# A change to a kernel

A Trainium2 kernel in raw Bass. Each change is traced through the code before it is run; then its result is given, and at the end why.

## The inputs

From the reference program:

~~~python
D_MODEL = 1024
BATCH = 1
SEQ = 256
DEPTH = 2
N_BRANCH = 4
HEAD_DIM = 64
BRANCH_WIDTH = D_MODEL // N_BRANCH
N_HEADS = BRANCH_WIDTH // HEAD_DIM
NORM_EPS = 1e-6
RW_DECAY_LORA = 64
RW_AAA_LORA = 64
RW_GATE_LORA = 128
RW_DECAY_SCALE = 0.606531
RW_LN_EPS = 64e-5
SB_BLOCK = 128
RET_CHUNK = 128
RET_GN_EPS = 1e-5
ROPE_BASE = 10000.0
CONV_WIDTH = 31
CONV_LN_EPS = 1e-5
D_FF = 2816
N_EXPERTS = 8
TOP_K = 2
D_FF_EXPERT = 1408
MOE_BLOCK = 256
RW_IN = 3 * BRANCH_WIDTH + RW_DECAY_LORA + RW_AAA_LORA + RW_GATE_LORA
SB_IN = 3 * BRANCH_WIDTH
RET_IN = 4 * BRANCH_WIDTH
CONV_IN = 2 * BRANCH_WIDTH
N_IN = RW_IN + SB_IN + RET_IN + CONV_IN
MIX_SPLITS = [RW_IN, RW_IN + SB_IN, RW_IN + SB_IN + RET_IN]
RW_SPLITS = [BRANCH_WIDTH, 2 * BRANCH_WIDTH, 3 * BRANCH_WIDTH,
             3 * BRANCH_WIDTH + RW_DECAY_LORA, 3 * BRANCH_WIDTH + RW_DECAY_LORA + RW_AAA_LORA]
RMS_EPS = 1e-6
ROPE_THETA = 500000.0
SSD_HEAD_DIM = 64
SSD_D_INNER = D_MODEL
SSD_GROUPS = 4
def setup_inputs(seed=0):
    out = dict(first_inputs(seed))
    for name, value in second_inputs(seed + 1).items():
        if name != "x":
            out[name + "_2"] = value
    return out
def setup_inputs(seed=0):
    import zlib
    import numpy as np
    out = dict(_drawn_inputs(seed))
    spreads = {}
    factors = {'rw_k_k': 3.319,
     'rw_ln_b': 8.0,
     'sb_q_norm': 2.706,
     'conv_b': 6.321,
     'conv_ln_b': 8.0,
     'even_conv_b_2': 6.727,
     'even_q_norm_2': 8.0,
     'even_k_norm_2': 8.0,
     'odd_norm_w_2': 6.285,
     'odd_q_norm_2': 8.0,
     'odd_k_norm_2': 8.0}
    for name, (base, spread) in spreads.items():
        noise = np.random.default_rng([zlib.crc32(name.encode()), seed]).standard_normal(out[name].shape)
        drawn = base * np.exp(spread * noise) if base else spread * noise
        out[name] = jnp.asarray(drawn.astype(out[name].dtype))
    for name, factor in factors.items():
        out[name] = (out[name] * factor).astype(out[name].dtype)
    return out
~~~

## The kernel

This version passes the check below. Parts that the changes do not touch are left out, as marked.

~~~python
import concourse.bass as bass
from concourse import mybir
from contextlib import ExitStack
from collections import namedtuple
import numpy as np
F = mybir.dt.float32
U32 = mybir.dt.uint32
I32 = mybir.dt.int32
R = mybir.dt.float32r
ALU = mybir.AluOpType
ACT = mybir.ActivationFunctionType
AX = mybir.AxisListType
# ... lines 13 to 133 left out
def loads(w):
# ... lines 135 to 196 left out
    cols("og", W, 3072, 4096)
    for k in range(4):
        piece("oo.2", k, w["odd_w_out_2"][0][256 * k:256 * k + 256, :])
# ... lines 200 to 209 left out
    def on(self, *name):
        engine, value = ("PE", 1) if self.known is None else self.known[name]
        return self.sems[engine], value
# ... lines 213 to 217 left out
    def wait_ge(self, sem, n):
        return self
# ... lines 220 to 223 left out
def build(nc, w, cst, par, xT, outT):
    ctx = ExitStack()
    with ctx:
# ... lines 227 to 238 left out
        ring_lo = nc.alloc_sbuf_tensor_at("s_ring_lo", [128, RAW * SLOT], R, offset=ring_at)
        h_at = nc.sbuf_base
        Hh_, Hl_, wh_ = (sb(k, n, dt=R) for k, n in (("Hh", 2048), ("Hl", 2048), ("wh", PARTS * SLOT)))
# ... lines 242 to 245 left out
        Z_ = nc.alloc_sbuf_tensor_at("s_arena_r", [128, ARENA], R, offset=base)
        B = [ctx.enter_context(nc.psum_tensor(f"b{i}", [128, 512], F)) for i in range(8)]
        LOADS, li = loads(w)
# ... lines 249 to 256 left out
        def on(*name):
            return counts[0].on(*name)
# ... lines 259 to 275 left out
        def two_parts(ar, *shape):
            return ar(*shape, dt=R), ar(*shape, dt=R)
# ... lines 278 to 303 left out
        def in_place(ar, *shape):
            at = ar.at
            return ar(*shape), Arena(at)(*shape, dt=R)
# ... lines 307 to 464 left out
        Gm, Ym, AR = rw(2, 4, 256), rw(2, 4, 64), rw(2, 4, 2, 64)
# ... lines 466 to 916 left out
        def rwkv_pe(e, l):
# ... lines 918 to 957 left out
            for q in range(4):
                o = 64 * (q % 2)
                for h2 in range(2):
# ... lines 961 to 965 left out
                    for hh in range(2):
                        h = 2 * h2 + hh
                        for s_, z in ((0, bz), (1, kz)):
                            a0 = 256 * hh + 128 * s_
                            last = mm(e, b[o:o + 64, a0:a0 + 128], z[:, h % 2, h // 2, 64 * q:64 * q + 64], AR[:, h // 2, q, :, :], True)
# ... lines 971 to 992 left out
            for q in range(4):
# ... lines 994 to 1001 left out
                if q:
                    e.wait_ge(*on("y", l, q - 1))
                    for i in range(2):
                        last = mm(e, b6[hs, 128 * i:128 * i + 128], AR[:, i, q, 0, :], St[:, i, :], True)
# ... lines 1006 to 1013 left out
                for i in range(2):
                    if q:
                        mm(e, b6[:, 256 + 64 * i:320 + 64 * i], St[:, i, :], AR[:, i, q, 1, :], True)
# ... lines 1017 to 1086 left out
        def rwkv_dve(e, l):
# ... lines 1088 to 1146 left out
            for i in range(2):
                e.tensor_tensor(AR[:, i, :, 0, :], ch(kk)[:, i], ch(Pm)[:, i], MUL).then_inc(*up("V"))
                e.tensor_tensor(AR[:, i, :, 1, :], ch(r)[:, i], ch(Pp)[:, i], MUL).then_inc(*up("V", "AR", l, i))
# ... lines 1150 to 1220 left out
        def walk(plan, reciprocals=False, **steps):
            steps["."] = steps.pop("bulk")
            for letter in plan:
                if letter == "R":
# ... lines 1225 to 1331 left out
        m_P = [ma(2, 256, dt=R) for _ in range(2)]
        m_PT = [[ma(T, dt=R) for _ in range(2)] for _ in range(3)]
        m_tok = [ma(2, 1024, dt=R) for _ in range(2)]
# ... lines 1335 to 1861 left out
                    else:
                        ts(e, un, raw[:, j, :], pc(key), None, MUL).then_inc(*up("V", "unturned", name, s))
                if s:
                    tmp, tm2, un = tmps[s - 1]
                    e.wait_ge(*on("turn", name, s - 1))
                    e.tensor_tensor(tm2, banks2[(s - 1) % 2][:, T:2 * T], c({"even": "spe", "odd": "sp"}[name]), MUL).then_inc(*up("V"))
                    e.wait_ge(*on("cos part", name, s - 1))
                    e.wait_ge(*now("V"))
                    e.tensor_tensor(raw[:, tiles[s - 1][0], :], tmp, tm2, ADD).then_inc(*up("V", "turned", name, s - 1))
                yield
        def turn_pool(e, name, tiles, tmps):
            for s in range(len(tiles) + 1):
                if s:
                    tmp, tm2, un = tmps[s - 1]
                    if s >= 3:
                        e.wait_ge(*on("turned", name, s - 3))
                    e.wait_ge(*on("unturned", name, s - 1))
                    pool_free(e)
                    e.tensor_tensor(tmp, un, c({"even": "cpe", "odd": "cp"}[name]), MUL).then_inc(*up("G", "cos part", name, s - 1))
        Case = namedtuple("Case", "after banks parts sums blocks vals out gate part")
        Buffers = namedtuple("Buffers", "v t d m")
        def attend_buffers(ar, n, groups):
            return Buffers([[ar(n) for _ in range(2)] for _ in range(2)], [[ar(n) for _ in range(2)] for _ in range(2)],
                           [[[ar(128) for _ in range(groups)] for _ in range(2)] for _ in range(2)], [ar(3, 2, groups) for _ in range(2)])
        def attend_pe(e, name, cases, z):
            for t in range(len(cases) + 2):
                if t < len(cases):
                    case = cases[t]
                    for a in case.after:
                        e.wait_ge(*on(*a))
                    if t >= 3:
                        e.wait_ge(*on("attended", name, t - 3))
                    if name == "oo" and t >= 2:
                        e.wait_ge(*on("weights by key", name, t - 2, 1))
                    for at, n, qs, keys, _, _ in case.parts:
                        for hh in range(2):
                            last = mm(e, case.banks[hh][:, at:at + n], qs(hh), keys(hh), True)
                    last.then_inc(*up("PE", "scores", name, t))
                if 1 <= t <= len(cases):
                    case = cases[t - 1]
                    for hh in range(2):
                        e.wait_ge(*on("diagonal", name, t - 1, hh))
                        for j, k in enumerate(case.blocks):
                            last = mm(e, case.banks[hh][:, 128 * j:128 * j + 128], z.v[(t - 1) % 2][hh][:, 128 * j:128 * j + 128],
                                      z.d[(t - 1) % 2][hh][k], True)
                        last.then_inc(*up("PE", "weights turned", name, t - 1, hh))
                if t >= 2:
                    case = cases[t - 2]
                    if name == "eo" and t == 2:
                        for z_ in v_in:
                            e.wait_ge(z_, 16 * 8 * 3)
                    if name == "oo" and t == 2:
                        e.wait_ge(*on("out", li["ov", 3], 1))
                    for hh in range(2):
                        e.wait_ge(*on("weights by key", name, t - 2, hh))
                    for n, (val, at, w_, to) in enumerate(case.vals):
                        for hh in range(2):
                            last = mm(e, case.banks[0][HALVES[hh], to:to + w_], val(hh), z.t[t % 2][hh][:, at:at + w_], n == 0)
                    last.then_inc(*up("PE", "values", name, t - 2))
                yield
        def attend_dve(e, name, cases, z):
            for t in range(len(cases) + 2):
                if t >= 3 and cases[t - 3].part is not None:
                    attend_rest(e, name, cases[t - 3])
                if t < len(cases):
                    case, m = cases[t], z.m[t % 2]
                    e.wait_ge(*on("scores", name, t))
                    for hh in range(2):
                        v = z.v[t % 2][hh]
                        if t >= 2:
                            e.wait_ge(*on("weights turned", name, t - 2, hh))
                        for at, n, _, _, f_, mask in case.parts:
                            stt(e, v[:, at:at + n], case.banks[hh][:, at:at + n], f_(hh), mask, MUL, ADD).then_inc(*up("V"))
                        e.wait_ge(*now("V"))
                        for k, (at, n) in enumerate(case.sums):
                            last = e.tensor_reduce(m[:, 0, hh, k:k + 1], v[:, at:at + n], AX.X, MIN)
                            last.then_inc(*(up("V", "top", name, t, hh) if k == len(case.sums) - 1 else up("V")))
                if t >= 2:
                    case = cases[t - 2]
                    o = case.banks[0][:, 0:max(to + w_ for _, _, w_, to in case.vals)]
                    e.wait_ge(*on("values", name, t - 2))
                    if case.gate.shape != o.shape:
                        o = o.rearrange("p (a m) -> p a m", a=2)
                    stt(e, case.out, o, 0.5, case.gate, MUL, MUL).then_inc(*up("V", "attended", name, t - 2))
                yield
                if t < len(cases):
                    m = z.m[t % 2]
                    for hh in range(2):
                        e.wait_ge(*on("weights", name, t, hh))
                        e.reciprocal(m[:, 2, hh, :], m[:, 1, hh, :]).then_inc(*up("V", "one over sum", name, t, hh))
                    yield
            attend_rest(e, name, cases[-1])
        def attend_rest(e, name, case):
            j, hi, (whole, lo) = case.part
            e.wait_ge(*on("hid hi", name, j))
            e.tensor_tensor(lo, whole, hi.bitcast(F), SUB).then_inc(*up("V", "hid lo", name, j))
        def attend_act(e, name, cases, z):
            for t in range(len(cases) + 2):
                if t < len(cases):
                    case, m = cases[t], z.m[t % 2]
                    for hh in range(2):
                        v = z.v[t % 2][hh]
                        e.wait_ge(*on("top", name, t, hh))
                        for k, (at, n) in enumerate(case.sums):
                            last = exp(e, v[:, at:at + n], v[:, at:at + n], scale=-1.0, bias=m[:, 0, hh, k:k + 1], accum_out=m[:, 1, hh, k:k + 1])
                            last.then_inc(*(up("A", "weights", name, t, hh) if k == len(case.sums) - 1 else up("A")))
                if 1 <= t <= len(cases):
                    n = 128 * len(cases[t - 1].blocks)
                    if t >= 3:
                        e.wait_ge(*on("values", name, t - 3))
                    for hh in range(2):
                        e.wait_ge(*on("weights turned", name, t - 1, hh))
                        copy(e, z.t[(t - 1) % 2][hh][:, 0:n], cases[t - 1].banks[hh][:, 0:n]).then_inc(*up("A", "weights by key", name, t - 1, hh))
                if t < len(cases):
                    if name == "oo":
                        yield
                    for hh in range(2):
                        e.wait_ge(*on("one over sum", name, t, hh))
                        if t >= 2:
                            e.wait_ge(*on("weights turned", name, t - 2, hh))
                        for k in range(len(cases[t].sums)):
                            last = copy(e, z.d[t % 2][hh][k], ident, scale=z.m[t % 2][:, 2, hh, k:k + 1])
                            last.then_inc(*(up("A", "diagonal", name, t, hh) if k == len(cases[t].sums) - 1 else up("A")))
                if t >= 2 and cases[t - 2].part is not None:
                    j, hi, (whole, _) = cases[t - 2].part
                    e.wait_ge(*on("attended", name, t - 2))
                    copy(e, hi, whole).then_inc(*up("A", "hid hi", name, j))
                yield
        def out_pe(e, name, part, nt, banks):
            for j in range(nt // 2):
                down_pe(e, name, part, j, nt, j == 0, banks)
                yield
        def out_act(e, name, nt):
            for j in range(nt // 2):
                rounds(e, li[f"{name}.2", j])
                yield
        def out_dve(e, name, nt):
            for j in range(nt // 2):
                rests(e, li[f"{name}.2", j])
                yield
        ea = Arena(0)
        y_lo, xbc, zs = Arena(0)(8, T, dt=R), ea(16, T), ea(8, T)
        dtT, dtm, cs = ea(T, p=16), ea(T, p=16), ea(T, p=16)
        tokd, nA = ea(2, 2, 16), ea(1, p=16)
        e_at = ea.at
        xd, cbm = ea(2, 1024), ea(384)
        e_u = [ea(384) for _ in range(2)]
        second = Arena(8 * T, ea.at)
        e_raw, e_v, e_g, (e_oT, e_oTlo) = ea(24, T), ea(2, 1536), ea(4, T), in_place(ea, 4, T)
        y_hi = Arena(ea.at)(8, T, dt=R)
        e_tmps = [tuple(ea(T) for _ in range(3)) for _ in range(2)]
        e_gt = ea(2, T)
        e_vn = [ea(2, T), e_gt]
        e_gt2 = Arena(e_at + 2048 + 384)(2, T)
        pa = Arena(e_at, e_at + 2048 + 384)
        e_pad = [pa(2, T + 3) for _ in range(2)]
        e_acc = [pa(2, T) for _ in range(2)]
        cw, cbi = pa(16, 4), pa(16)
        e_sq = [e_oT[:, 0:2, :], e_oT[:, 2:4, :]]
        e_z = attend_buffers(second, 512, 1)
        e_oThi = second(4, T, dt=R)
        e_tiles = []
        for hp in range(4):
            e_tiles += [(4 * g + hp, "eqn", False) for g in range(3)] + [(12 + 4 * g + hp, "ekn", True) for g in range(3)]
        e_tmps = [e_tmps[s % 2] for s in range(len(e_tiles))]
        dm = c("dil")
# ... lines 2028 to 2106 left out
        def silu_act(e, p, b, tmp):
            rounds(e, p)
            e.wait_ge(*on("used", p))
            if p - 1 in (li["eg", 0], li["og", 0], li["og", 1], li["og", 2]):
# ... lines 2111 to 2285 left out
        EVEN = "." + ".D" * 25 + "Q" + ".Q" * 14 + "AQRQ" * 5 + "ARYARYARY" + "OYAOA" + "OOOO"
# ... lines 2287 to 2290 left out
        def even_pe(e):
# ... lines 2292 to 2303 left out
            walk(EVEN, bulk=dil_pe(e), D=ssd_pe(e), Q=turn_pe(e, "even", e_tiles, (B[3], B[7]), e_tmps, 24),
# ... lines 2305 to 2337 left out
                    j = u - 1
                    e.wait_ge(*on("tap sum", j))
                    e.activation(xbc[:, 2 * j:2 * j + 2, :], e_acc[j % 2], ACT.Tanh).then_inc(*up("A", "tap tanh", j))
            walk(EVEN, bulk=dil_act(e), D=ssd_act(e), A=attend_act(e, "eo", e_cases, e_z), Y=y_act(e), O=out_act(e, "eo", 12))
            sums_act(e, 5)
        def even_dve(e):
            norm_dve(e, 4, zs)
            ts(e, cw, pcs("ecw").rearrange("p (a b) -> p a b", a=16), 0.5, None, MUL).then_inc(*up("V"))
            ts(e, cbi, pcs("ecb"), 0.5, None, MUL).then_inc(*up("V", "tap weights"))
            def conv_out(j):
                e.wait_ge(*on("tap tanh", j))
                xo = xbc[:, 2 * j:2 * j + 2, :]
                stt(e, xo, xo, 1.0, e_acc[j % 2], ADD, MUL).then_inc(*up("V", "xbc", j))
            for u in range(13):
                name, j = CONV[u]
                p = li[name, j]
                rests(e, p)
                if (name, j) == ("ez", 0):
                    e.wait_ge(*on("out", li["edt", 0]))
                if name == "exbc":
                    if j:
                        conv_out(j - 1)
                    e.wait_ge(*on("out", p))
                    for t in range(3):
                        if t:
                            e.wait_ge(*now("V"))
                        for i in range(2):
                            f, acc = 2 * j + i, e_acc[j % 2][:, i, :]
                            last = stt(e, acc, e_pad[j % 2][:, i, t:t + T], cw[:, f, t:t + 1], acc, MUL, ADD)
                            last.then_inc(*(up("V", "tap sum", j) if (t, i) == (2, 1) else up("V")))
                elif name == "edt":
                    conv_out(7)
                else:
                    e.wait_ge(*on("silu", p))
                    stt(e, zs[:, 2 * j:2 * j + 2, :], e_gt, 1.0, two(B[u % 8]), ADD, MUL).then_inc(*up("V", "out", p))
                    if j == 0:
                        ts(e, dtT, dtT, pc("edt", 0, 0, 16), None, ADD).then_inc(*up("V", "dt biased"))
                    if j == 2:
                        step_sizes_dve(e)
            e.wait_ge(c2_in, 16)
            walk(EVEN, reciprocals=True, bulk=dil_dve(e), D=ssd_dve(e), Q=turn_dve(e, "even", e_tiles, (B[3], B[7]), e_tmps, e_raw),
                 A=attend_dve(e, "eo", e_cases, e_z), Y=y_dve(e), O=out_dve(e, "eo", 12))
            for j in range(4):
                add_X(e, 5, j, two(e_out[j]), on("used", li["eo.2", 5]))
        def even_pool(e):
            e.wait_ge(*on(*x_done(4, 3)))
            for z in e_pad:
                pool_free(e)
                last = e.memset(z[:, :, 0:3], 0.0)
                last.then_inc(*(up("G", "tap pads") if z is e_pad[1] else up("G")))
            e.wait_ge(c2_in, 16)
            turn_pool(e, "even", e_tiles, e_tmps)
        oa = Arena(0)
        o_raw = oa(16, T)
        o_v, o_g, (o_oT, o_oTlo) = oa(2, 1024), oa(8, T), in_place(oa, 8, T)
        o_sq = [o_oT[:, 0:2, :], o_oT[:, 2:4, :]]
        o_tmps = [tuple(oa(T) for _ in range(3)) for _ in range(2)]
        o_z = attend_buffers(oa, 384, 2)
        o_gt = oa(2, T)
        o_oThi = oa(8, T, dt=R)
        o_rs = factor_view(rt_, 16)
        o_tiles = []
        for hp in range(8):
            o_tiles += [(hp, "oqn", False), (8 + hp, "okn", True)]
        o_tmps = [o_tmps[s % 2] for s in range(len(o_tiles))]
        def odd_case(hp):
            ca = c("ca")
            def part(i, at, mask):
                return (at, 128 * i + 128, lambda hh: o_raw[HALVES[hh], hp, 128 * i:128 * i + 128],
                        lambda hh: o_raw[HALVES[hh], 8 + hp, 0:128 * i + 128], lambda hh: o_rs[:, i, hp, hh:hh + 1], mask)
            def val(blk):
                return lambda hh: o_v[:, blk, 64 * (2 * hp + hh):64 * (2 * hp + hh) + 64]
            f2 = slice(hp - 1, hp + 1)
            after = [("turned", "odd", 2 * hp + 1)]
            if hp == 2:
                after.append(("out", li["ov", 3], 0))
            return Case(after, ((B[0], B[2], B[4])[hp % 3], (B[1], B[3])[hp % 2]),
                        [part(0, 0, ca[:, 128:256]), part(1, 128, ca)], [(0, 128), (128, 256)], [0, 1, 1],
                        [(val(0), 0, 256, 0), (val(1), 256, 128, 128)], o_oT[:, hp, :], o_g[:, hp, :],
                        (hp // 2, o_oThi[:, f2, :], (o_oT[:, f2, :], o_oTlo[:, f2, :])) if hp % 2 else None)
# ... lines 2418 to 2424 stand in the diff
        def odd_free(u):
            name, j = ODDP[u - 1 if ODDP[u][0] == "og" else u - 2]
            return ("out", li[name, j], 1 if ODDP[u][0] == "og" else u % 2) if name == "ov" else ("out", li[name, j])
        def oddp_pe(e):
            for u, (name, j) in enumerate(ODDP):
                p, b = li[name, j], odd_bank(u)
                if u >= 2:
                    e.wait_ge(*on(*odd_free(u)))
                if name == "ov":
                    token(e, p, u % 2, b)
                    yield
                    continue
                if u == 0:
                    first_piece(e, 5, p, b)
                    yield
                else:
                    e.wait_ge(*on("lo", p))
                    column_tile(e, p, b, H, 0)
                    yield
                    column_tile(e, p, b, H, 1).then_inc(*up("PE", "used", p))
                if name == "oqk" and j:
                    qk_sums(e, p - 1, 16, 2 * j - 2, o_sq[(j - 1) % 2])
                if name == "oqk" and j == 7:
                    qk_sums(e, p, 16, 14, o_sq[1])
                yield
        def oddp_act(e):
            for u, (name, j) in enumerate(ODDP):
                p, b = li[name, j], odd_bank(u)
                if name == "ov":
                    if u % 2 == 0:
                        rounds(e, p)
                    e.wait_ge(*on("half" if u % 2 == 0 else "used", p))
                    copy(e, o_v[:, u % 2, 256 * j:256 * j + 256], b[:, 0:256]).then_inc(*up("A", "out", p, u % 2))
                    yield
                    continue
                yield
                if name == "oqk":
                    qk_evac(e, p, j, b, o_raw, o_sq, 2 * j, False)
                else:
                    silu_act(e, p, b, o_gt)
                yield
        def oddp_dve(e):
            for u, (name, j) in enumerate(ODDP):
                p, b = li[name, j], odd_bank(u)
                if name == "ov":
                    if u % 2 == 0:
                        rests(e, p)
                    yield
                    continue
                yield
                if name == "oqk":
                    rests(e, p)
                    if j == 7:
                        qk_factors(e, p, 16, "odd")
                else:
                    silu_dve(e, p, b, o_gt, o_g[:, 2 * j:2 * j + 2, :])
                yield
        def odd_out_pe(e):
            e.wait_ge(*on("attended", "oo", 5))
            for j in (2, 3):
                e.wait_ge(*on("out", li["og", j]))
            yield from out_pe(e, "oo", odd_part, 8, B[4:8])
        def odd_pe(e):
            norm_pe(e, 5)
            walk(ODD, bulk=oddp_pe(e), Q=turn_pe(e, "odd", o_tiles, (B[6], B[7]), o_tmps, 16),
                 A=attend_pe(e, "oo", o_cases, o_z), O=odd_out_pe(e))
        def odd_act(e):
            for k in (0, 2, 4, 6):
                norm_act(e, 5, o_raw, k)
            walk(ODD, reciprocals=True, bulk=oddp_act(e), A=attend_act(e, "oo", o_cases, o_z), O=out_act(e, "oo", 8))
        def odd_dve(e):
            norm_dve(e, 5, o_raw)
            walk(ODD, reciprocals=True, bulk=oddp_dve(e), Q=turn_dve(e, "odd", o_tiles, (B[6], B[7]), o_tmps, o_raw),
                 A=attend_dve(e, "oo", o_cases, o_z), O=out_dve(e, "oo", 8))
            for j in range(4):
                add_X(e, 6, j, two(B[4 + j]), on("used", li["oo.2", 3]))
        def odd_pool(e):
            turn_pool(e, "odd", o_tiles, o_tmps)
        def tensor_program(e):
            mix_pe(e, 0)
# ... lines 2505 to 2586 left out
~~~

## The check

Each version is built for the chip and then run in the instruction-level simulator with its race detector on. The run must end, and the outputs must be finite and agree with the reference within bounds. A version can fail by a data race, a semaphore race, a deadlock, NaN or inf, wrong values, a read of memory that it has not written, or a refusal by the build. The simulator fills memory that was never written with NaN and refuses most reads of bytes that still belong to an earlier tile.

## Change 1, to the kernel above

~~~diff
--- before.py
+++ after.py
@@ -2418,7 +2418,7 @@
         o_cases = [odd_case(hp) for hp in range(8)]
         odd_part = lambda k: (o_oThi[:, k, :], o_oTlo[:, k, :])
         ODDP = [("oqk", j) for j in range(8)] + [("ov", j) for j in range(4) for _ in range(2)] + [("og", j) for j in range(4)]
-        ODD = "." * 16 + "..Q.Q.QA.QR.QA.QR.Q.." + "AQ.RQ" * 5 + "A.R" + "AOAOOO"
+        ODD = "." * 16 + ".QQ.Q.QQ.AR.QQ.AR...." + "AQRQ." * 5 + "AR." + "AOAOOO"
         assert ODD.count(".") == 32
         def odd_bank(u):
             return B[5] if ODDP[u][0] == "og" else B[4 + u % 2]
~~~

### Trace

1. The diff has one hunk and changes only the string `ODD`. The middle becomes `".QQ.Q.QQ.AR.QQ.AR...."`, the repeated group becomes `"AQRQ."`, and the last `"A.R"` becomes `"AR."`. No buffer, bank or shape changes. The order of `oddp_*`, `turn_*` and `attend_*` segments changes on PE, ACT and DVE. Touched through this order: B[0]..B[7], `o_v`, `o_g`, `o_oT`, the turn temporaries and the PE, A, V semaphores.

2. Do the counts fit? New middle: dots 1+1+1+1+1+1+4 = 10, Q 2+1+2+2 = 7, A 2, R 2. The groups add 5 dots, 10 Q, 5 A, 5 R; the tail adds one dot, A and R, then two A. Dots 16+10+5+1 = 32, which the assert accepts. Q = 17 = `len(tiles) + 1`; A = 10 = `len(cases) + 2`; R = 8, one for each case. All agree.

3. Can a score step precede its turned tiles, giving a deadlock? Case hp waits `("turned", "odd", 2 * hp + 1)`, raised in Q number 2hp+3. Case 0 needs Q3, and five Q precede A1. Case 1 needs Q5, and seven precede A2. Case 2 needs Q7, exactly the seven before A3. Case 3 needs Q9, done in the first group; case 7 needs Q17, done in the fifth group before A8. No cycle arises here.

4. Does B[4] or `o_v` get used too early? The ov passes take dots 17 to 24, the first eight middle dots. Case 2 uses B[4] at A3, after all ten middle dots, and waits `("out", li["ov", 3], 0)`; values at t == 2 wait `("out", li["ov", 3], 1)`. Both copies are issued on ACT before its A3, so these waits are met.

5. Does R before Q or the dot break the attention chain? R is the second segment in `attend_dve` and `attend_act`; its waits "weights" and "one over sum" name work of the same t, and the waits "weights turned" and "attended" in `attend_act` name case t - 2. R still follows its own A. PE gets no `reciprocals=True`. This order ends without a cycle.

6. Which DVE reads relied on R for order? `stt(e, case.out, o, 0.5, case.gate, MUL, MUL)` reads `o_g[:, hp, :]`, written on the same DVE by `silu_dve(... o_g[:, 2 * j:2 * j + 2, :])`. In `oddp_dve` an og pass yields first, so the writes fall on dots 26, 28, 30 and 32.

7. Case 0 is read at A3, after dot 26. Within A3 the segment runs `e.wait_ge(*now("V"))` before the gate read, so the write is complete. og1 (dot 28, second group) is read from A5, and og2 (dot 30, fourth group) from A7; both A segments have t < 8 and hence the same wait.

8. og3 is different. Its write is at dot 32 and case 6 reads `o_g[:, 6, :]` at A9, where t = 8. There `if t < len(cases)` is false, so no `now("V")` runs. What remains is `attend_rest` for case 5, waiting "hid hi" 2, then the wait on "values" 6.

9. Did anything order it before? In the old tail, dot 32 precedes R. The reciprocals of case 7 count on V after the silu write; ACT's diagonal 7 waits "one over sum" 7; PE at t = 8 waits "diagonal" 7, then issues values 6. Hence DVE's wait on "values" 6 implied that the og3 write was done.

10. In the new tail R precedes dot 32. The reciprocal's V count is now lower than that of the silu write, so the chain through diagonal 7 proves nothing about it. "hid hi" 2 comes from ACT's t = 7 and depends on "attended" 5, also earlier. PE's wait on "weights by key" 6 is earlier too. `odd_out_pe` waits `("out", li["og", j])`, but on PE after A9.

11. Does queue order suffice? The Trainium skill's VectorE page says that the drain does not make a same-engine read after write safe without a semaphore. It adds that one intervening op removed the staleness in a measurement, and `attend_rest` does stand between; that is an observation, not a semaphore. The kernel's own tap loop waits `now("V")` between dependent ops even with another op between. The body of `silu_dve` is left out; the verdict rests on the printed waits.

12. Weighing: counts, turned tiles, B[4] and `o_v` hold. The one fault is the unordered write and read of `o_g[:, 6, :]` on DVE at A9, which the race detector should report whatever the timing.

Verdict before the run: it fails with a data race (chance of passing: 15 in 100).

### Result

The version failed with a data race.

~~~text
RaceCondition: Single-core race (core 0)
READ(s_arena) without proper synchronization with prior op WRITE(s_arena) which is DVE instruction #1828, but this READ is only synchronized with DVE instructions through #1826.
Prior Instruction I-17758 : DVE TensorScalarPtr wait:S[scalar_done]>=1037 out=[dt.float32@s_arena_set+7680:[[24072, 128], [1, 512]]] in=[dt.float32@s_arena_set+15896:[[24072, 128], [1, 512]], 1, dt.float32@b5_set:[[512, 128], [1, 512]]] op0=AluOpType.add reverse0=False op1=AluOpType.mult reverse1=False apply_transpose=False is_tensor_scalar_addr=False is_scalar_tensor_tensor=True is_tensor_tensor_scan=False negate_second_output=False  update:S[vector_done]++1
Current Instruction I-17762 : DVE TensorScalarPtr wait:S[tensor_done]>=873 out=[dt.float32@s_arena_set+9728:[[24072, 128], [1, 256]]] in=[dt.float32@b0_set:[[512, 128], [1, 256]], 0.5, dt.float32@s_arena_set+7680:[[24072, 128], [1, 256]]] op0=AluOpType.mult reverse0=False op1=AluOpType.mult reverse1=False apply_transpose=False is_tensor_scalar_addr=False is_scalar_tensor_tensor=True is_tensor_tensor_scan=False negate_second_output=False  update:S[vector_done]++1
~~~

## Why change 1 failed

Another version passed the same check. Against the failing version:

~~~diff
--- before.py
+++ after.py
@@ -1942,6 +1942,8 @@
                     e.wait_ge(*on("values", name, t - 2))
                     if case.gate.shape != o.shape:
                         o = o.rearrange("p (a m) -> p a m", a=2)
+                    if name == "oo":
+                        e.wait_ge(*on("out", li["og", (t - 2) // 2]))
                     stt(e, case.out, o, 0.5, case.gate, MUL, MUL).then_inc(*up("V", "attended", name, t - 2))
                 yield
                 if t < len(cases):
~~~

The message pair is the og 3 gate write and the case 6 gate read. With T = 256, `o_raw` takes 4096 elements and `o_v` 2048, so `o_g` starts at 6144. 7680 is 6144 + 6·256, `o_g[:, 6, :]`, and the 512 written are slots 6 and 7. The read's output at 9728 is 8192 + 1536, `o_oT[:, 6, :]`.

The write falls on dot 32. The new tail `"AR."` puts R before it, where `"A.R"` put it after. In the old order case 7's reciprocals followed the write. ACT's diagonals wait on "one over sum" 7, PE waits on "diagonal" 7 before values 6, and DVE waits on "values" 6 before the read. In the new order that chain proves only an earlier V count, "through #1826", while the write is #1828. At t = 8 `e.wait_ge(*now("V"))` is also skipped.

The added `e.wait_ge(*on("out", li["og", (t - 2) // 2]))` waits for og 3 at t = 8. That is a real semaphore order, so a cure.

The deciding rule is the message's, and the VectorE page agrees that the drain does not make a same-engine read after write safe. Harm on a chip is unclear: that page measured one intervening DVE op removing staleness, and `attend_rest` intervenes here. Not run.

The trace in hindsight. Steps 8 to 10 decided it: the write at dot 32, the skipped `now("V")` at t = 8, and the chain through diagonal 7 broken by moving R. The message's offsets 7680 and 9728 confirm slot 6 and case 6.

Recounted against the code: 32 dots, 17 Q, 10 A, 8 R; silu on dots 26, 28, 30 and 32; og1 read from A5 and og2 from A7. 

The result settles the doubt of step 11: neither queue order nor the intervening `attend_rest` satisfies the checker. Steps 5 and 9 rest on `walk`, and steps 6 and 11 on `silu_dve`, whose bodies are left out. No second fault was named.

To carry over. When a schedule string moves a segment past a producer, check each later same-engine read of that producer, the last trips above all, for a semaphore wait. It may have been ordered only by a chain through other engines that started after the producer.
